# A change to a kernel

A Trainium2 kernel in raw Bass. Each change is traced through the code before it is run; then its result is given, and at the end why.

## The inputs

From the reference program:

~~~python
D_MODEL = 1024
BATCH = 1
SEQ = 256
DEPTH = 1
CTX_LEN = 256
GRID_W = 64
A_HEADS = 4
A_DK = 128
A_DV = 128
A_KW = A_HEADS * A_DK
A_VW = A_HEADS * A_DV
A_CHUNK = 64
B_WIDTH = 512
HYENA_ORDER = 2
HYENA_SHORT = 3
HYENA_EMB = 33
HYENA_BANDS = (HYENA_EMB - 1) // 2
HYENA_FFN = 64
HYENA_FAST_DECAY = 0.3
HYENA_SLOW_DECAY = 1.5
HYENA_TARGET = 1e-2
HYENA_SHIFT = 0.05
HYENA_L1_EPS = 1e-6
D_FF = 2816
N_MOD = 9
RMS_EPS = 1e-6
COL_V = 0
COL_FFW = COL_V + A_VW
COL_FBW = COL_FFW + A_KW
COL_Q = COL_FBW + A_KW
COL_G = COL_Q + A_KW
COL_HY = COL_G + A_VW
COL_MERGE = COL_HY + 3 * B_WIDTH
IN_COLS = COL_MERGE + 2 * D_MODEL
DEPTH_2 = 2
Q_BLOCK = 128
RET_CHUNK = 128
NORM_EPS = 1e-6
DIFF_HEADS = 4
DIFF_HEAD_DIM = 64
DIFF_V_DIM = 2 * DIFF_HEAD_DIM
DIFF_WIDTH = DIFF_HEADS * DIFF_V_DIM
PARTIAL_ROT_DIM = DIFF_HEAD_DIM // 4
PARTIAL_ROPE_THETA = 500000.0
RET_HEADS = 4
RET_KEY_DIM = 128
RET_VAL_DIM = 128
RET_WIDTH = RET_HEADS * RET_VAL_DIM
RET_ROPE_THETA = 10000.0
def setup_inputs(seed=0):
    out = dict(first_inputs(seed))
    for name, value in second_inputs(seed + 1).items():
        if name != "x":
            out[name + "_2"] = value
    return out
def setup_inputs(seed=0):
    import zlib
    import numpy as np
    out = dict(_drawn_inputs(seed))
    spreads = {}
    factors = {'ctx': 7.348,
     'c_ctx': 5.254,
     'hgrn_lb_logits': 8.0,
     'hyena_conv_b': 5.967,
     'hyena_freq1': 4.463,
     'hyena_freq2': 6.006,
     'diff_q_norm_2': 8.0,
     'diff_k_norm_2': 8.0,
     'diff_lam_q2_2': 8.0,
     'diff_subln_2': 5.293,
     'ret_group_norm_2': 7.334,
     'gqa_q_norm_2': 8.0,
     'gqa_k_norm_2': 8.0}
    for name, (base, spread) in spreads.items():
        noise = np.random.default_rng([zlib.crc32(name.encode()), seed]).standard_normal(out[name].shape)
        drawn = base * np.exp(spread * noise) if base else spread * noise
        out[name] = __import__('jax').numpy.asarray(drawn.astype(out[name].dtype))
    for name, factor in factors.items():
        out[name] = (out[name] * factor).astype(out[name].dtype)
    return out
~~~

## The kernel

This version passes the check below. Parts that the changes do not touch are left out, as marked.

~~~python
import math
from contextlib import ExitStack
import numpy as np
import concourse.bass as bass
from concourse import mybir
F32 = mybir.dt.float32
F32R = mybir.dt.float32r
U8 = mybir.dt.uint8
ALU = mybir.AluOpType
ACT = mybir.ActivationFunctionType
AX = mybir.AxisListType.X
ds = bass.ds
P = 128
T = 256
# ... lines 15 to 33 left out
PI_SAFE = 3.1415925
N_MOD, N_WIN = 9 * D // COLS, 6144 // COLS
N_LEAD = 2 * D // COLS
N_REST = N_MOD - N_LEAD
N_UP, N_DOWN, N_BR, N_OUT = DFF // P, DFF // (P * ROWK), 512 // (P * ROWK), D // (P * ROWK)
G_MOD = 0
G_UP1 = G_MOD + N_LEAD
G_DOWN1 = G_UP1 + N_UP
G_WIN = G_DOWN1 + N_DOWN
G_PA = G_WIN + N_WIN
G_PB = G_PA + N_BR
G_OUT1 = G_PB + N_BR
G_UP2 = G_OUT1 + N_OUT
G_DOWN2 = G_UP2 + N_UP
G_LAYER = G_DOWN2 + N_DOWN
N_PROJ, N_MIN, N_MOUT = 30, MLP // COLS, MLP // (P * ROWK)
O_BR = N_PROJ
O_OUT = O_BR + 3 * N_BR
O_MIN = O_OUT + N_OUT
O_MOUT = O_MIN + N_MIN
PER_LAYER = O_MOUT + N_MOUT
PANELS = G_LAYER + LAYERS * PER_LAYER
# ... lines 56 to 62 stand in the diff
R_OUT1 = R_PB + N_BR
R_DOWN2 = R_OUT1 + N_OUT
R_LAYER = R_DOWN2 + N_DOWN
RO_BR = 0
RO_OUT = RO_BR + 3 * N_BR
RO_MOUT = RO_OUT + N_OUT
R_PER_LAYER = RO_MOUT + N_MOUT
assert PER_LAYER % UNROLL == 0 and R_PER_LAYER % 2 == 0
def columns(*sizes):
    out, at = {}, 0
    for name, n in sizes:
        out[name] = (at, n)
        at += n
    return out, at
VEC1, NV1 = columns(("c", 2 * KD), ("mod_b", 72), ("logit0", 8), ("logit1", 8), ("a_norm", 1), ("conv_w", 36),
                    ("conv_b", 12), ("hy_bias", 8), ("final", 8), ("b1", 1), ("fr1", 1), ("b2", 1), ("fr2", 1))
VEC2, NV2 = columns(("attn_norm", 8), ("mlp_norm", 8), ("dq_norm", 1), ("dk_norm", 1), ("gq_norm", 1), ("gk_norm", 1),
                    ("subln", 1), ("ret_gain", 4), ("decay", 8), ("lam_q", 2), ("lam_k", 2), ("lam_init", 1),
# ... lines 81 to 86 stand in the diff
FREQ = np.concatenate([np.arange(0, T, 4), np.arange(2, T, 4), np.arange(1, T, 2)])
def shape_constants():
    f4 = np.float32
    p = np.arange(P)
    mats = {n: np.zeros((P, k), f4) for n, (_, k) in MATS.items()}
    mats["ident"][:] = np.eye(P)
    for r in range(2 * UNROLL):
        mats["fold"][p % 32 == r, r] = 1
    mats["block64"][:] = (p[:, None] // 64 == p[None] // 64)
    mats["after"][:] = p[:, None] > p[None]
    mats["before"][:] = p[:, None] < p[None]
    def rotation(m, base, half):
        for i in range(half):
            m[base + half + i, base + i] = -1
            m[base + i, base + half + i] = 1
    for b in (0, 64):
        rotation(mats["rot_part"], b, 8)
        rotation(mats["rot_axial"], b, 16)
        rotation(mats["rot_axial"], b + 32, 16)
    rotation(mats["rot_ret"], 0, 64)
    pos = np.arange(T, dtype=f4)
    def angles(pos, dim, theta):
        inv = f4(theta) ** (-np.arange(0, dim, 2, dtype=f4) / f4(dim))
        return (pos[:, None] * inv[None, :]).astype(f4)
    tabs = {n: np.zeros((P, k), f4) for n, (_, k) in TABS.items()}
# ... lines 112 to 130 stand in the diff
    tabs["behind"][:] = np.maximum(j - i, 0).reshape(P, -1)
    masks = np.zeros((P, len(LEVELS) + 1, P), f4)
    for n, h in enumerate(LEVELS):
        same = (p[:, None] // (2 * h)) == (p[None] // (2 * h))
        first = (p // h) % 2 == 0
        masks[:, n] = same & (first[:, None] != first[None])
    masks[:, -1] = np.eye(P)
    quarter = D // 4
    omega = (1.0 / (f4(10000.0) ** (np.arange(quarter, dtype=f4) / f4(quarter)))).astype(f4)
    rows = T // 64
    ar = np.arange(rows, dtype=f4)[:, None] * omega
    ac = np.arange(64, dtype=f4)[:, None] * omega
    er = np.concatenate([np.sin(ar), np.cos(ar)], -1)
    ec = np.concatenate([np.sin(ac), np.cos(ac)], -1)
    half = KD // 2
    posemb = np.concatenate([er.T.reshape(half, P, rows).transpose(1, 0, 2).reshape(P, -1),
                             ec.T.reshape(half, P, 64).transpose(1, 0, 2).reshape(P, -1)], 1).astype(f4)
    n = 2 * T
    f = FREQ
    def dft(t):
        w = 2 * np.pi * ((t[:, None] * f[None]) % n) / n
        im = -np.sin(w)
# ... lines 153 to 174 left out
    z = np.concatenate([tt[:, None], np.cos(ang), -np.sin(ang)], -1).astype(f4)
# ... lines 176 to 180 left out
    return {
        "mats": np.concatenate([mats[k] for k in MATS], 1),
        "tabs": np.concatenate([tabs[k] for k in TABS], 1),
# ... lines 184 to 189 left out
def build(nc, stream, xT, ctxT, vec1, vec2, lbrow, hyw, mats, tabs, masks, posemb, hyc, window, zT, spectra, out):
    with ExitStack() as ctx:
# ... lines 192 to 200 left out
        big = sb("big", [P, 50, T])
        bigf = big[:].rearrange("p c t -> p (c t)")
# ... lines 203 to 215 left out
        ps = ctx.enter_context(nc.psum_tensor("ps", [P, 8, 512], F32))
# ... lines 217 to 226 left out
        def chunks(a, n):
            return big[:, a:a + n, :]
# ... lines 229 to 236 left out
        def mt(name):
            a = MATS[name][0]
            return mat[:, a:a + P]
        ident = mt("ident")
# ... lines 241 to 252 left out
        S = W(3072, TT, HEADS, T)
# ... lines 254 to 271 left out
        flb = scol[:, 0:4]
        KF_BANK = (6, 7, 4, 5)
        idft = W(6144, 4, T)
        Kf = W(1024, 2, 4, 512)
        dft = W(9216, TT, 512)
        ZC = (4, 8, 16)
        uT = W(5120, TT, 512)
        ptmp = uT
        Pi = W(0, 2, 512)
        Pf = bigf[:, 44 * T:48 * T].rearrange("p (a b) -> p a b", b=512)
        DQ, DK, GQ, GK, RQ, RK, RG, GT = 0, 4, 8, 12, 14, 18, 22, 26
        tab = W(0, NTABS)
        def tb(name):
            a, n = TABS[name]
            return ws[:, a:a + n]
        VD = W(NTABS, TT, 512)
        VR = W(NTABS + 1024, TT, 512)
        VG = W(NTABS + 2048, TT, P)
        tmpA = NTABS + 2304
        nsq = W(tmpA, 4, T)
        nrs = W(tmpA + 1024, 4, T)
        nrot = W(tmpA + 2048, 4, T)
# ... lines 294 to 303 stand in the diff
        def hid_src(t):
            if t == T:
                return lambda i: big[:, ds(i * ROWK, ROWK), :]
            return lambda i: big[:, ds(i * (2 * ROWK), 2 * ROWK), :].rearrange("p (k b) t -> p k (b t)", b=2)
        def chunk_src(c0):
            return lambda i: big[:, ds(i * ROWK + c0, ROWK), :]
        def halves(x, hh):
            b = x.rearrange("p (n u s) -> p n u s", u=2, s=hh)
            return b[:, :, 0], b[:, :, 1]
        gates = [flatc(MG + 12, 4), flatc(MG + 8, 4)]
        both_keys = W(6144, HEADS * TT * P)
        def block_gates(d, hh):
            if hh == 1:
                return gates[d]
            n = HEADS * TT * P // hh
            at_ = 1024 + 1024 * d + (1024 - 2 * n)
            return ws[:, at_:at_ + n]
        UP = LEVELS[::-1]
        N_SCORE = len(UP) + 3
        key_row = W(5120, HEADS * TT * P)
        def woven(flat, x, n, hh):
            two = flat[:, x * P:x * P + 2 * (HEADS * TT * P + hh)].rearrange("p (u r) -> p u r", u=2)[:, :, 0:n]
            return two.rearrange("p u (b w s) -> p u b w s", w=2, s=hh)[:, :, :, 0].rearrange("p u b s -> p b u s")
        smx = sb("smx", [P, 4, 8])
        Dm = [W(tmpA + 5120, TT, T), W(tmpA + 1024, TT, T), W(tmpA + 1536, TT, T)]
        sD = [W(tmpA + 2048, TT, T), W(tmpA + 2560, TT, T)]
        PLAIN = (DQ, DQ + 2, DK, DK + 2, GQ, GQ + 2, GK, RQ, RQ + 2, RK, RK + 2, RG, RG + 2) + tuple(range(GT, GT + 24, 2))
        N_VALUES, N_HEADS = 5, 16
        K_ORDER = (4, 5, 6, 7, 0, 1, 2, 3)
        XHALVES = ((4, 5), (6, 7), (0, 1), (2, 3))
        squares_of = [bigf[:, 8192 + n * 2048:8192 + (n + 1) * 2048].rearrange("p (b t) -> p b t", t=2 * T) for n in range(2)]
# ... lines 335 to 341 stand in the diff
        ROPE_IN = {9: 0, 11: 1, 13: 2, 14: 3, 15: 4, 17: 5}
        PAIRS = 16
        RET_SCORES, RET_OUT = (2, 4, 6, 8), (3, 5, 7, 9)
        BRANCHES = ((DQ, 0), (RQ, 8), (GQ, 16))
        BRANCH_BANKS = ((4, 5, 0, 1), (2, 3, 6, 7), (4, 5, 0, 1))
        OUT_BANKS = (2, 3, 6, 7)
        BRANCH_AT = (N_BR, N_BR + 1, 2 * N_BR, 2 * N_BR + 1, 0, 1)
        squares_c = W(NTABS, 4, T)
        per = {}
        def lsem(name, n=0):
            s = sem(name)
            per[name] = n
            return s
        landed = [sem(f"landed{i}") for i in range(SLOTS)]
        hi_done = sem("hi_done")
        lo_done = sem("lo_done")
        panel_used = sem("panel_used")
        act_hi = sem("act_hi")
        act_lo = sem("act_lo")
        vec_in = sem("vec_in")
        small_in = sem("small_in")
        v2all_in = sem("v2all_in")
# ... lines 364 to 390 left out
        dve_link = lsem("dve_link", DVE_LINKS)
        act_link = lsem("act_link", ACT_LINKS)
# ... lines 393 to 396 left out
        sums_out = lsem("sums_out", 9)
        sq_done, sum_done, rstd_done = lsem("sq_done", 8), lsem("sum_done", 2), lsem("rstd_done", 2)
        norm_scaled, norm_hi, norm_lo = lsem("norm_scaled", 16), lsem("norm_hi", 16), lsem("norm_lo", 16)
        x_free = lsem("x_free", 2)
        silu_done, hid_done = sem("silu_done"), sem("hid_done")
        res_done = lsem("res_done", 4)
        folded, summed, inv_done, inv_sq = lsem("folded", 2), lsem("summed", 2), lsem("inv_done", 2), sem("inv_sq")
        part_mean, both_logs, final_done = sem("part_mean"), sem("both_logs"), sem("final_done")
        turned_rstd, token_set = lsem("turned_rstd", 1), lsem("token_set", 1)
        xq_done = sem("xq_done")
        win_out = sem("win_out")
        lb_diff, lb_sig, lb_set = sem("lb_diff"), sem("lb_sig"), sem("lb_set")
        cf_done, cln_done, ck_done, csum_done, cdec_done, ckey_done, cst_done, cst_out = (
            sem(n) for n in ("cf_done", "cln_done", "ck_done", "csum_done", "cdec_done", "ckey_done", "cst_done",
                             "cst_out"))
        xf_done, block_done = sem("xf_done"), sem("block_done")
        keys_summed, lv_mul, lv_score, lv_sel = (sem(n) for n in ("keys_summed", "lv_mul", "lv_score", "lv_sel"))
        keys_up, row_set = sem("keys_up"), sem("row_set")
        qe_done, o_done, osq_done, osum_done, orstd_done, oa_done = (
            sem(n) for n in ("qe_done", "o_done", "osq_done", "osum_done", "orstd_done", "oa_done"))
        conv_done, fl_mm, fl_arg, fl_sin, h3_mm, win_mul, abs_done, l1_mm, kf_mm, kf_done = (
            sem(n) for n in ("conv_done", "fl_mm", "fl_arg", "fl_sin", "h3_mm", "win_mul", "abs_done", "l1_mm", "kf_mm",
                             "kf_done"))
        turn_done, uT_done, uf_mm, pf_done, y_mm, z_done = (
            sem(n) for n in ("turn_done", "uT_done", "uf_mm", "pf_done", "y_mm", "z_done"))
        gate_done, gates_added = lsem("gate_done", 6), lsem("gates_added", 2)
        gate1_done = sem("gate1_done")
        gate1_on = sem("gate1_on")
        gate_on = lsem("gate_on", 4)
# ... lines 426 to 432 stand in the diff
        sub_sq, sub_sum, sub_rs, sub_done = (lsem("sub_" + n, 1) for n in ("sq", "sum", "rs", "done"))
        gn_mean, gn_cen, gn_sq, gn_sum, gn_rs, gn_done = (
            lsem("gn_" + n, 1) for n in ("mean", "cen", "sq", "sum", "rs", "done"))
        relu_done, m_done = lsem("relu_done", N_MIN), lsem("m_done", N_MIN)
        layer_done = sem("layer_done")
        def boundary_gain(j):
            if j == 0:
                return lambda k: gains[:, 0, k:k + 1]
            return lambda k: m2(j // 2, ("attn_norm", "mlp_norm")[j % 2], k)
        def at(s, l, c, base=0):
            return l * per[s.name] + (base + c)
        def panel_loop(eng, first, count, body):
            phase = first[1] if isinstance(first, tuple) else first
            g0 = first[0] if isinstance(first, tuple) else first
            if count >= 2 * UNROLL:
                with eng.Fori(0, count // UNROLL) as i:
                    for j in range(UNROLL):
                        body(i * UNROLL + j, g0 + (i * UNROLL + j), (phase + j) % UNROLL)
            else:
                for j in range(count - count % UNROLL):
                    body(j, g0 + j, (phase + j) % UNROLL)
            for j in range(count - count % UNROLL, count):
                body(j, g0 + j, (phase + j) % UNROLL)
        def layer_panel(l, off):
            return (l * PER_LAYER + (G_LAYER + off), G_LAYER + off)
        block = ctx.enter_context(nc.Block())
        @block.sync
        def _(sp):
# ... lines 461 to 509 left out
            for b, (k, _) in enumerate(XHALVES):
# ... lines 511 to 514 left out
        def _(pool):
# ... lines 516 to 562 left out
        def _(dve):
# ... lines 564 to 570 left out
            def lstep(ins):
                link[1] += 1
                ins.then_inc(dve_link, 1)
                dve.wait_ge(dve_link, at(dve_link, link[0], link[1]))
# ... lines 575 to 600 left out
            def norm_step(k, n, src, gain, shift, dst0):
# ... lines 602 to 604 left out
                if k < KD:
                    v.scalar_tensor_tensor(tmp[:, k], src[:, k], gain(k), rstd[:, n % 2], ALU.mult, ALU.mult
# ... lines 607 to 625 left out
            def boundary(j, out0, end, add, next_low):
                gain = boundary_gain(j)
                def lows(b):
                    for k in XHALVES[b]:
                        dve.wait_ge(norm_hi, (5 + j) * KD + 2 * b + XHALVES[b].index(k) + 1)
                        v.scalar_tensor_tensor(xlo[:, k, 0:T], h[:, k], gain(k), xhi[:, k, 0:T].bitcast(F32), ALU.mult,
# ... lines 632 to 832 left out
            for d in range(2):
                for c in range(HEADS):
                    n = 4 * d + c
                    last = v.tensor_scalar(gates[d][:, c * T:(c + 1) * T], big[:, KF[d] + c], scol[:, 24 + n:25 + n],
# ... lines 837 to 891 left out
            def convolve(c0, c1):
                for c in range(c0, c1):
                    src = big[:, HY + c]
                    dst = big[:, ZC[c // 4] + c % 4]
# ... lines 896 to 910 left out
            for o in range(2):
# ... lines 912 to 928 left out
                for c in range(4):
                    if c % 2 == 0:
                        dve.wait_ge(y_mm, 2 * o + c // 2 + 1)
                    z, g = big[:, ZC[0] + c], big[:, ZC[1 + o] + c]
# ... lines 933 to 980 left out
                return add
            residual(6, G_OUT1 + N_OUT, scaled_add(mcolumn(5, 0), 0), lambda: mixed_low(N_OUT))
            norm(4, h, gcol(4), mcolumn(6, 0), 0)
            dve.wait_ge(v2all_in, 16)
            v.tensor_tensor(gains[:, 0], m1("final", 0, KD), m2(0, "attn_norm", 0, KD), ALU.mult).then_inc(final_set, 1)
            up_stage(G_UP2, 1, T)
            dve.wait_ge(hid_done, 2 * KFF)
            row_stage(G_DOWN2, N_DOWN, hid_src(T), R_DOWN2, R_DOWN2, T, begun=True, last=False)
            def down2(b):
                for k in XHALVES[b]:
                    last = v.scalar_tensor_tensor(h[:, k], ps[:, 4 + k // 2, (k % 2) * T:(k % 2 + 1) * T], gcol(7)(k), h[:, k],
                                                  ALU.mult, ALU.add)
                last.then_inc(res_done, 1)
            dve.wait_ge(final_set, 1)
            boundary(0, 9, G_DOWN2 + N_DOWN, down2, lambda: low(G_LAYER, G_LAYER % SLOTS))
            for l in range(LAYERS):
                link[0], link[1] = l, 0
                def low_next(i):
                    low(l * PER_LAYER + (G_LAYER + i + 1), (G_LAYER + i + 1) % SLOTS)
                def head_scale(n):
                    c, w, gain = ROPES[n][:3]
                    dve.wait_ge(rp_rs, at(rp_rs, l, n + 1))
# ... lines 1003 to 1015 stand in the diff
                def evict(i):
                    dve.wait_ge(panel_used, l * PER_LAYER + (G_LAYER + i + 1))
                    out2 = chunks(PLAIN[i - N_VALUES], 2)
                    v.tensor_tensor(out2, ps[:, i % 2].rearrange("p (c t) -> p c t", t=T),
                                    rstd[:, 0].unsqueeze(1).to_broadcast([P, 2, T]), ALU.mult).then_inc(proj_out, 1)
                def first_scales():
                    dve.wait_ge(inv_sq, 1)
                    v.tensor_tensor(nsq[:, 2], ps[:, 7, 0:T], nsq[:, 1], ALU.mult).then_inc(part_mean, 1)
                    dve.wait_ge(both_logs, 1)
                    v.tensor_tensor(rstd[:, 0], rstd[:, 1], nsq[:, 3], ALU.mult).then_inc(inv_done, 1)
                def finish_first():
                    for k in range(KD):
                        last = v.scalar_tensor_tensor(h[:, k], h[:, k], m1("final", k), rstd[:, 1], ALU.mult, ALU.mult)
                    last.then_inc(final_done, 1)
                def lam_parts():
                    v.tensor_tensor(scol[:, 32:34], m2(l, "lam_q", 0, 2), m2(l, "lam_k", 0, 2), ALU.mult).then_inc(lam_mul, 1)
                    v.tensor_tensor(scol[:, 34:35], m2(l, "subln"), m2(l, "one_less"), ALU.mult)
                def lam_whole():
                    dve.wait_ge(lam_exp, at(lam_exp, l, 1))
                    lstep(v.tensor_tensor(scol[:, 36:37], scol[:, 39:40], scol[:, 38:39], ALU.subtract))
                    v.tensor_scalar(scol[:, 40:48], scol[:, 48:56], -1.0, None, ALU.mult)
                    v.tensor_tensor(scol[:, 36:37], scol[:, 36:37], m2(l, "lam_init"), ALU.subtract).then_inc(lam_set, 1)
                    dve.wait_ge(lam_set, at(lam_set, l, 1))
                dve.wait_ge(tab_in, 16)
                def decay(g):
                    arg = Dm[g % 3].rearrange("p u t -> p (u t)")
                    lstep(v.tensor_scalar(arg, tb("ahead"), scol[:, 40 + g:41 + g], None, ALU.mult))
                    v.scalar_tensor_tensor(arg, tb("behind"), scol[:, 44 + g:45 + g], arg, ALU.mult, ALU.add).then_inc(rt_arg, 1)
                for i in range(N_HEADS):
                    if i > N_VALUES:
                        if i == N_VALUES + 1:
# ... lines 1047 to 1069 left out
                def top(n):
                    dve.wait_ge(sc_mm, at(sc_mm, l, n + 1))
                    st = stats(n)
                    lstep(v.tensor_reduce(st[:, 0:2], ps[:, 2:4, 0:T], AX, ALU.max, negate=True))
                    v.tensor_scalar(st[:, 2:4], st[:, 0:2], 0.125, None, ALU.mult).then_inc(sc_max, 1)
                def weights(n):
                    dve.wait_ge(sc_exp, at(sc_exp, l, n + 1))
                    st, e = stats(n), ew[n % 2]
                    lstep(v.reciprocal(st[:, 6:8], st[:, 4:6]))
                    if n < 8:
                        lstep(v.tensor_tensor(st[:, 7:8], st[:, 7:8], scol[:, 36:37], ALU.mult))
                        lstep(v.tensor_scalar(e[:, 0], e[:, 0], st[:, 6:7], None, ALU.mult))
# ... lines 1082 to 1105 left out
                def subln_scale():
                    dve.wait_ge(sub_rs, at(sub_rs, l, 1))
                    v.scalar_tensor_tensor(flatc(DQ, 4), flatc(DQ, 4), scol[:, 34:35], nrs.rearrange("p c t -> p (c t)"),
                                           ALU.mult, ALU.mult).then_inc(sub_done, 1)
                def centre():
                    dve.wait_ge(gn_mean, at(gn_mean, l, 1))
                    for b in range(2):
                        last = v.scalar_tensor_tensor(flatc(RQ + 2 * b, 2), ps[:, 4 + b], -1.0 / P, flatc(RQ + 2 * b, 2),
                                                      ALU.mult, ALU.add)
                    last.then_inc(gn_cen, 1)
                def group_scale():
                    dve.wait_ge(gn_rs, at(gn_rs, l, 1))
                    for g in range(HEADS):
                        last = v.scalar_tensor_tensor(big[:, RQ + g], big[:, RQ + g], m2(l, "ret_gain", g), nrot[:, g],
                                                      ALU.mult, ALU.mult)
                    lstep(last)
# ... lines 1122 to 1147 left out
                v.tensor_tensor(flatc(RQ, 4), flatc(RQ, 4), flatc(RG, 4), ALU.mult).then_inc(gn_done, 1)
# ... lines 1149 to 1170 left out
                def gated_last(b):
# ... lines 1172 to 1175 left out
                    lstep(gated(2, b))
# ... lines 1177 to 1245 left out
        def _(act):
# ... lines 1247 to 1253 left out
            def lstep(ins):
                link[1] += 1
                ins.then_inc(act_link, 1)
                act.wait_ge(act_link, at(act_link, link[0], link[1]))
# ... lines 1258 to 1268 left out
            def boundary(j):
                gain = boundary_gain(j)
                def high(b):
                    act.wait_ge(res_done, 4 * j + b + 1)
                    for k in XHALVES[b]:
                        a.activation(xhi[:, k, 0:T], h[:, k], ACT.Identity, scale=gain(k)).then_inc(norm_hi, 1)
# ... lines 1275 to 1484 left out
            act.dma_start(tab, tabs).then_inc(tab_in, 16)
# ... lines 1486 to 1498 left out
            for l in range(LAYERS):
# ... lines 1500 to 1522 left out
                def head_square(n):
                    act.wait_ge(proj_out, at(proj_out, l, (7, 9, 11, 12)[n] - N_VALUES))
                    c, w = ROPES[n][:2]
                    a.activation(nsq[:, 0:w], chunks(c, w), ACT.Square).then_inc(rp_sq, 1)
                def head_rms(n):
                    w = ROPES[n][1]
                    act.wait_ge(rp_sum, at(rp_sum, l, n + 1))
                    if n:
                        act.wait_ge(rp_n, at(rp_n, l, n))
                    rms(nrs[:, 0:w], ps[:, 2:4].rearrange("p b (c t) -> p (b c) t", t=T)[:, 0:w], 64, 0, lstep
                        ).then_inc(rp_rs, 1)
                for i in range(N_HEADS):
                    if i < N_VALUES:
# ... lines 1536 to 1562 left out
                def attended(p):
                    act.wait_ge(pv_mm, at(pv_mm, l, p + 1))
                    a.activation(big[:, DQ + p if p < 4 else GQ + p - 4], ps[:, 7, 0:T], ACT.Identity
                                 ).then_inc(pv_out, 1)
                def retained(f):
                    act.wait_ge(rt_pv, at(rt_pv, l, f + 1))
                    a.activation(big[:, RQ + f], ps[:, 5, 0:T], ACT.Identity).then_inc(rt_out, 1)
# ... lines 1570 to 1577 left out
                for n in range(PAIRS):
# ... lines 1579 to 1583 left out
                    if n == 11:
                        act.wait_ge(sub_sum, at(sub_sum, l, 1))
                        rms(nrs, ps[:, 4:6].rearrange("p b (c t) -> p (b c) t", t=T), P, 1, lstep).then_inc(sub_rs, 1)
                    if n == 12:
                        act.wait_ge(gn_cen, at(gn_cen, l, 1))
                        a.activation(squares_c, chunks(RQ, 4), ACT.Square).then_inc(gn_sq, 1)
                    if n == 13:
                        act.wait_ge(gn_sum, at(gn_sum, l, 1))
                        rms(nrot, ps[:, 4:6].rearrange("p b (c t) -> p (b c) t", t=T), P, 1, lstep).then_inc(gn_rs, 1)
# ... lines 1593 to 1596 left out
                    if n == PAIRS - 1:
                        act.wait_ge(proj_out, at(proj_out, l, N_PROJ - N_VALUES))
# ... lines 1599 to 1606 left out
                    if n == 9:
                        act.wait_ge(pv_out, at(pv_out, l, 4))
                        a.activation(squares_c, chunks(DQ, 4), ACT.Square).then_inc(sub_sq, 1)
# ... lines 1610 to 1623 left out
                def square(i, g, s):
                    j = (s - mfirst[1]) % UNROLL
                    act.wait_ge(relu_done, at(relu_done, l, 1) + i)
                    a.activation(big[:, ds(i * 2, 2), :].rearrange("p c t -> p (c t)"), rtmp[j % 2], ACT.Square
# ... lines 1628 to 1640 left out
        def _(pe):
            mm = nc.tensor.matmul
            def product(out, w_hi, w_lo, x_hi, x_lo, first, last):
                mm(out, w_hi, x_hi, start=first, stop=False, skip_group_check=True)
                mm(out, w_hi, x_lo, start=False, stop=False, skip_group_check=True)
                return mm(out, w_lo, x_hi, start=False, stop=last, skip_group_check=True)
            def feature_panel(s, outs, x0, t, of=(0, 1)):
                for c in of:
# ... lines 1649 to 1654 left out
            def token_panel(s, outs, x0, n, beside=None):
                for u, out in enumerate(outs):
                    for k in range(KD):
                        x = slice(x0 + u * P, x0 + (u + 1) * P)
                        c = slice(k * COLS, k * COLS + n)
# ... lines 1660 to 1663 left out
            def row_panel(s, r, outs, t, first, last, by_banks=False, beside=None, order=range(KD)):
                for n, j in enumerate(order):
                    out, opens = outs[j]
                    for k in range(ROWK):
                        w = slice(k * D + j * P, k * D + (j + 1) * P)
# ... lines 1669 to 1675 left out
            def streamed(s, outs, x0, t, base, token=False, order=range(KD)):
                for n, k in enumerate(order):
                    pe.wait_ge(norm_lo, base + (n + 1))
                    for c, (out, opens) in enumerate(outs):
                        w = slice(k * COLS, (k + 1) * COLS) if token else slice(k * COLS + c * P, k * COLS + (c + 1) * P)
                        x = slice(x0 + c * P, x0 + (c + 1) * P) if token else slice(x0, x0 + t)
# ... lines 1682 to 1685 left out
            def boundary_sums(j):
                pe.wait_ge(folded, j + 1)
                for n in range(2 if j == 0 else 1):
                    last = mm(ps[:, 6 + n, 0:T], ones[:], squares_of[n][:, 0, 0:T], start=True, stop=True)
                last.then_inc(summed, 1)
            def last_panel(s, outs, t, beside=lambda: None, behind=lambda: None):
                for k in range(KD):
                    for c, (out, opens) in enumerate(outs):
                        w = slice(k * COLS + c * P, k * COLS + (c + 1) * P)
# ... lines 1695 to 1722 left out
            def norm_sum(n, bank, b, sq):
                pe.wait_ge(sq_done, sq)
                for k in (2 * b, 2 * b + 1):
                    x = bigf[:, (n % 2) * 2048 + k * T:(n % 2) * 2048 + (k + 1) * T]
                    last = mm(ps[:, bank, 0:T], ones[:], x, start=k == 0, stop=k == KD - 1, skip_group_check=True)
# ... lines 1728 to 1746 left out
            def halves_of(b):
                return [ps[:, b, 0:T], ps[:, b, T:2 * T]]
            pe.wait_ge(c_silu, 1)
            def mod_product(n, panel):
                i, j = divmod(n, UNROLL)
                at_ = C_AT - 2 * j
                for k in range(KD):
                    q = 32 * (k % 4)
                    last = mm(ps[q:q + 32, mod_bank(i), 0:COLS], cst[:, k, at_:at_ + 32], panel[:, k * COLS:(k + 1) * COLS],
# ... lines 1756 to 1770 left out
            def turn(i):
# ... lines 1772 to 1781 left out
                for c in range(2):
                    last = mm(ps[:, turn_bank(i), 8 * c:8 * c + 8], mrow[:, i % 2, c * P:(c + 1) * P], fold, start=True, stop=True)
                last.then_inc(mod_turned, 1)
            def filter_layer(n):
# ... lines 1786 to 1789 left out
                for q in range(2):
                    r = slice(64 * q, 64 * q + 64)
                    last = mm(ps[r, 5, 0:T], (hw1, hw2)[n][r], (zfeat, h2)[n][r], start=True, stop=True)
                last.then_inc(fl_mm, 1)
            def taps(o, u):
# ... lines 1795 to 1801 left out
                for d in range(2):
                    r = slice(64 * d, 64 * d + 64)
                    last = mm(ps[:, KF_BANK[2 * u + d]], h2[r, u * P:(u + 1) * P], hw3[r, o * 512:(o + 1) * 512], start=True, stop=True)
                last.then_inc(h3_mm, 1)
            def tap_sums(o):
                pe.wait_ge(abs_done, o + 1)
                pe.wait_ge(win_mul, 2 * o + 2)
                for u in range(TT):
                    last = mm(ps[:, 5], ones[:], ksum[:, u * 512:(u + 1) * 512], start=u == 0, stop=u == 1)
                last.then_inc(l1_mm, 1)
            def spectrum(o, ms):
                for m in ms:
# ... lines 1814 to 1820 left out
                    if m % 2 == 0:
                        for q, x in enumerate((keven, kodd)):
                            e = (m + q) * 64
                            last = mm(ps[64 * q:64 * q + 64, bank], fdft[:, e:e + 64], x, start=True, stop=True)
                    else:
                        for u in range(TT):
                            e = 256 + u * 256 + (m // 2) * P
                            last = mm(ps[:, bank], fdft[:, e:e + P], kern[:, 0, u * 512:(u + 1) * 512], start=u == 0, stop=u == 1)
                    last.then_inc(kf_mm, 1)
            def first_sum(n):
                pe.wait_ge(const_set, 3)
                pe.wait_ge(squares_folded, 3 * (n + 1))
                mm(ps[:, 2 + n, 0:T], ones[:], first_squares[n][:, 0:T], start=True, stop=True).then_inc(sum_done, 1)
# ... lines 1834 to 1849 left out
            for i in range(N_UP):
# ... lines 1851 to 1855 left out
                if i == 0:
                    pe.wait_ge(mod_copied, LEAD_GROUPS)
                    for k in range(KD):
                        pe.wait_ge(norm_lo, 2 * (k + 1))
                        for c, out in enumerate(up_out(i)):
                            w = slice(k * COLS + c * P, k * COLS + (c + 1) * P)
# ... lines 1862 to 1892 left out
            def win(i):
# ... lines 1894 to 1898 left out
                if i >= 6:
                    last = feature_panel(s, halves_of(bank), 0, T)
                else:
# ... lines 1902 to 1911 left out
                    else:
                        last = feature_panel(s, halves_of(bank), 0, T)
# ... lines 1914 to 1917 left out
            for d, order in enumerate(("after", "before")):
# ... lines 1919 to 1923 left out
                mm(ps[:, far], mt(order), lgc[:, far], start=True, stop=True)
                mm(ps[:, near], mt(order), lgc[:, near], start=True, stop=False)
                mm(ps[:, near], ones[:], lgc[:, far], start=False, stop=True).then_inc(csum_done, 1)
                win(N_FIRST + 2 * d + 1)
                pe.wait_ge(ckey_done, d + 1)
                for g in range(HEADS):
                    for u in range(TT):
                        last = mm(ps[:, 2 + d, g * P:(g + 1) * P], sc[d][:, u, g * P:(g + 1) * P], Vc[:, u, g * P:(g + 1) * P],
# ... lines 1932 to 1937 left out
            for n in range(N_SCORE):
# ... lines 1939 to 1951 left out
                for x in range(HEADS * TT):
                    g, u = divmod(x, TT)
                    d = n - len(UP) - 1
                    if n < len(UP):
                        last = mm(ps[:, bank + u, g * P:(g + 1) * P], key_row[:, x * P:(x + 1) * P],
                                  woven(ws[:, 7168:], x, P, UP[n]), start=True, stop=True)
                    elif n == len(UP):
                        last = mm(ps[:, bank + u, g * P:(g + 1) * P], both_keys[:, x * P:(x + 1) * P], q[:, x * P:(x + 1) * P],
                                  start=True, stop=True)
                    elif u == d:
                        last = mm(ps[:, bank, g * P:(g + 1) * P], flatc(KF[d], 4)[:, x * P:(x + 1) * P], QG[d][:, 2 * g + 1 - d],
# ... lines 1963 to 1968 left out
            for g in range(HEADS):
                for u in range(TT):
                    mm(halves_of(4 + g // 2)[g % 2], Vx[:, u, g * P:(g + 1) * P], S[:, u, g], start=u == 0 and g % 2 == 0,
                       stop=False, skip_group_check=True)
            pe.wait_ge(qe_done, 1)
            for g in range(HEADS):
                for d in range(2):
                    last = mm(halves_of(4 + g // 2)[g % 2], s0[d][:, g], EMf[d][:, g * T:(g + 1) * T], start=False,
# ... lines 1977 to 1979 left out
            for o in range(2):
                if o == 0:
                    pe.wait_ge(conv_done, 1)
                for c in range(4):
                    if o and c % 2 == 0:
                        pe.wait_ge(z_done, c // 2 + 1)
                    for u in range(TT):
                        last = nc.tensor.transpose(ps[:, u, c * P:(c + 1) * P], big[:, ZC[0] + c, u * P:(u + 1) * P], ident)
                last.then_inc(turn_done, 1)
                if o == 0:
                    pe.wait_ge(osq_done, 1)
                    for g in range(HEADS):
                        last = mm(halves_of(6 + g // 2)[g % 2], ones[:], EMf[0][:, g * T:(g + 1) * T], start=True, stop=True)
                    last.then_inc(osum_done, 1)
                pe.wait_ge(uT_done, o + 1)
                for m in range(4):
                    for u in range(TT):
                        last = mm(ps[:, m], dft[:, u, m * P:(m + 1) * P], uT[:, u], start=u == 0, stop=u == 1)
# ... lines 1998 to 2001 left out
                def inverse(m, c):
                    f = (Pf, Pi)[m // 2][:, m % 2, c * P:(c + 1) * P]
                    return mm(halves_of(6 + c // 2)[c % 2], f, idft[:, m], start=m == 0 and c % 2 == 0, stop=m == 3,
# ... lines 2005 to 2024 left out
            for l in range(LAYERS):
                def turn_rstd():
                    pe.wait_ge(inv_done, 2 * l + 1)
                    for u in range(TT):
                        last = mm(ps[:, 5, 2 * u:2 * u + 2], rstd[0:1, 0, u * P:(u + 1) * P], ones[0:1, 0:2], start=True, stop=True)
                    last.then_inc(turned_rstd, 1)
                def lam_sums():
                    pe.wait_ge(lam_mul, at(lam_mul, l, 1))
                    mm(ps[:, 4, 0:2], ones[:], scol[:, 32:34], start=True, stop=True).then_inc(lam_mm, 1)
                def proj(i):
                    pe.wait_ge(lo_done, l * PER_LAYER + (G_LAYER - N_LEAD + i + 1))
                    if 4 <= i < N_VALUES + 2:
                        pe.wait_ge(value_out, at(value_out, l, i - 3 if i < 6 else i - 1))
                    elif i >= N_VALUES + 2:
                        pe.wait_ge(proj_out, at(proj_out, l, i - 1 - N_VALUES))
                    s, j = (G_LAYER + i) % UNROLL, i if i < 4 else i % 2
                    if i == 0:
                        last = streamed(s, opened(halves_of(j)), 0, COLS, (5 + 2 * l) * KD, token=True, order=K_ORDER)
                    elif i < N_VALUES:
                        n = COLS if i < 4 else P
                        beside = {2: lambda: boundary_sums(0), 3: turn_rstd}.get(i) if l == 0 else None
                        last = token_panel(s, [ps[:, j, 0:n], ps[:, j, COLS:COLS + n]], 0, n, beside)
                    elif i < N_PROJ - 1:
                        last = feature_panel(s, halves_of(j), 0, T)
                    else:
                        last = last_panel(s, opened(halves_of(j)), T)
                    last.then_inc(panel_used, 1)
                def head_sums(n):
                    c, w = ROPES[n][:2]
                    pe.wait_ge(rp_sq, at(rp_sq, l, n + 1))
# ... lines 2055 to 2071 stand in the diff
                        boundary_sums(2 * l)
                    if l and i == 2:
# ... lines 2074 to 2081 stand in the diff
                    if n == 0:
                        pe.wait_ge(rp_done, at(rp_done, l, 2))
                    else:
                        pe.wait_ge(sc_exp, at(sc_exp, l, n))
                    if n == 8:
                        pe.wait_ge(rp_done, at(rp_done, l, 4))
                    hd, u = divmod(n, 2)
                    qc, kc = (DQ + hd, DK + hd) if n < 8 else (GQ + hd - 4, GK + (hd - 4) // 2)
                    for m in range(2):
                        r = slice(64 * m, 64 * m + 64)
                        last = mm(ps[:, 2 + m, 0:T], big[r, qc, u * P:(u + 1) * P], big[r, kc], start=True,
                                  stop=True)
                    last.then_inc(sc_mm, 1)
                def turn_weights(n):
                    pe.wait_ge(sc_w, at(sc_w, l, n + 1))
                    if n >= 1:
                        pe.wait_ge(sc_wT, at(sc_wT, l, n))
                    for x in range(2 if n < 8 else 4):
                        m, k = divmod(x, 2)
                        last = nc.tensor.transpose(ps[:, 6, x * P:(x + 1) * P], ew[n % 2][:, m, k * P:(k + 1) * P], ident)
                    last.then_inc(sc_turn, 1)
                def attend(p):
                    pe.wait_ge(sc_wT, at(sc_wT, l, 2 * p + 2))
                    if p >= 1:
                        pe.wait_ge(pv_out, at(pv_out, l, p))
                    for m in range(1 if p < 4 else 2):
                        for k in range(TT):
# ... lines 2109 to 2113 left out
                            last = mm(out_, val, wT[p % 2][:, m, k], start=k == 0, stop=k == TT - 1)
                    last.then_inc(pv_mm, 1)
                def retention_scores(g):
                    if g == 0:
                        pe.wait_ge(rp_done, at(rp_done, l, len(ROPES)))
                    else:
                        pe.wait_ge(rt_mul, at(rt_mul, l, g))
                    for u in range(TT):
                        last = mm(halves_of(4)[u], big[:, RK + g, u * P:(u + 1) * P], big[:, RQ + g], start=True, stop=True)
                    last.then_inc(rt_mm, 1)
                def retain(f):
# ... lines 2125 to 2127 left out
                    for u in range(TT):
                        last = mm(ps[:, 5, 0:T], VR[:, u, f * P:(f + 1) * P], sD[f % 2][:, u], start=u == 0, stop=u == TT - 1)
                    last.then_inc(rt_pv, 1)
                rl = l * R_PER_LAYER + R_LAYER
                def branch(n, i):
                    off = n * N_BR + i
                    pe.wait_ge(lo_done, layer_panel(l, O_BR + off)[0] - (N_LEAD - 1))
                    pe.wait_ge(act_lo, rl + RO_BR + off + 1)
                    outs = [(halves_of(BRANCH_BANKS[n][j // 2])[j % 2], j % 2 == 0) for j in range(KD)]
                    row_panel((G_LAYER + O_BR + off) % UNROLL, R_LAYER + RO_BR + off, outs, T, i == 0, i == N_BR - 1,
                              n == 2 and i == N_BR - 1).then_inc(panel_used, 1)
                def head_norm_sums(src, signal):
                    for x in range(4):
                        last = mm(halves_of(4 + x // 2)[x % 2], ones[:], src[:, x], start=True, stop=True)
                    last.then_inc(signal, 1)
                scores(0)
                for n in range(PAIRS):
                    i = N_HEADS + n
                    if i < N_PROJ:
                        proj(i)
                    else:
                        if i == N_PROJ:
                            pe.wait_ge(gn_rs, at(gn_rs, l, 1))
                            pe.wait_ge(proj_out, at(proj_out, l, N_PROJ - N_VALUES))
                        branch(0, i - N_PROJ)
# ... lines 2153 to 2160 stand in the diff
                        retention_scores(RET_SCORES.index(n))
                    if n in RET_OUT:
                        retain(RET_OUT.index(n))
                    if n == 10:
                        pe.wait_ge(sub_sq, at(sub_sq, l, 1))
                        pe.wait_ge(rt_out, at(rt_out, l, HEADS))
                        head_norm_sums(squares_c, sub_sum)
                    if n == 11:
                        pe.wait_ge(sub_rs, at(sub_rs, l, 1))
                        head_norm_sums(chunks(RQ, 4), gn_mean)
                    if n == 12:
                        pe.wait_ge(gn_sq, at(gn_sq, l, 1))
                        head_norm_sums(squares_c, gn_sum)
                attend(7)
                pe.wait_ge(pv_out, at(pv_out, l, 8))
                branch(1, 0)
                branch(1, 1)
                pe.wait_ge(gate_done, at(gate_done, l, 1))
                branch(2, 0)
                branch(2, 1)
                outs = [(halves_of(OUT_BANKS[j // 2])[j % 2], j % 2 == 0) for j in range(KD)]
                row_stage(layer_panel(l, O_OUT), N_OUT, rl + RO_OUT, R_LAYER + RO_OUT, outs, T, by_banks=True, order=K_ORDER)
                mfirst = layer_panel(l, O_MIN)
                def up(i, g, s):
# ... lines 2185 to 2187 left out
                    outs = halves_of((s - mfirst[1]) % 4)
# ... lines 2189 to 2231 left out
    at = np.cumsum([0, 512, 512, 512, 512, 512, 512, 512, 512, 128, 128, 3072])
# ... lines 2233 to 2275 left out
~~~

## The check

Each version is built for the chip and then run in the instruction-level simulator with its race detector on. The run must end, and the outputs must be finite and agree with the reference within bounds. A version can fail by a data race, a semaphore race, a deadlock, NaN or inf, wrong values, a read of memory that it has not written, or a refusal by the build. The simulator fills memory that was never written with NaN and refuses most reads of bytes that still belong to an earlier tile.

## Change 1, to the kernel above

~~~diff
--- before.py
+++ after.py
@@ -56,7 +56,7 @@
 REST_FROM = 8
 N_GROUP, LEAD_GROUPS = N_MOD // UNROLL, N_LEAD // UNROLL
 C_AT = 2 * (UNROLL - 1)
-DVE_LINKS, ACT_LINKS = 64, 6
+DVE_LINKS, ACT_LINKS = 68, 6
 R_DOWN1 = 0
 R_PA = R_DOWN1 + N_DOWN
 R_PB = R_PA + N_BR
@@ -81,6 +81,8 @@
                     ("one_less", 1))
 MATS, NMATS = columns(("ident", P), ("block64", P), ("after", P), ("before", P), ("rot_part", P), ("rot_axial", P),
                       ("rot_ret", P), ("fold", 2 * UNROLL))
+SWAP8 = [i ^ 8 if i < 16 else i for i in range(32)]
+SWAP16 = [i ^ 16 for i in range(32)]
 TABS, NTABS = columns(("cos_part", T), ("sin_part", T), ("cos_axial", T), ("sin_axial", T), ("cos_ret", T),
                       ("sin_ret", T), ("ahead", TT * T), ("behind", TT * T))
 HYC, NHYC = columns(("dft", TT * 512), ("fold_dft", 768), ("idft", 4 * T))
@@ -112,19 +114,19 @@
     a = angles(pos, 16, 500000.0)
     tabs["cos_part"][:] = 1
     for b in (0, 64):
-        for h in (0, 8):
+        for h, sign in ((0, -1), (8, 1)):
             tabs["cos_part"][b + h:b + h + 8] = np.cos(a).T
-            tabs["sin_part"][b + h:b + h + 8] = np.sin(a).T
+            tabs["sin_part"][b + h:b + h + 8] = sign * np.sin(a).T
     for off, q in ((0, np.repeat(np.arange(T // 64), 64)), (32, np.tile(np.arange(64), T // 64))):
         a = angles(q.astype(f4), 32, 10000.0)
         for b in (0, 64):
-            for h in (0, 16):
+            for h, sign in ((0, -1), (16, 1)):
                 tabs["cos_axial"][b + off + h:b + off + h + 16] = np.cos(a).T
-                tabs["sin_axial"][b + off + h:b + off + h + 16] = np.sin(a).T
+                tabs["sin_axial"][b + off + h:b + off + h + 16] = sign * np.sin(a).T
     a = angles(pos, 128, 10000.0)
-    for h in (0, 64):
+    for h, sign in ((0, 1), (64, -1)):
         tabs["cos_ret"][h:h + 64] = np.cos(a).T
-        tabs["sin_ret"][h:h + 64] = np.sin(a).T
+        tabs["sin_ret"][h:h + 64] = sign * np.sin(a).T
     j = (np.arange(TT)[None, :, None] * P + p[:, None, None])
     i = np.arange(T)[None, None, :]
     tabs["ahead"][:] = np.maximum(i - j, 0).reshape(P, -1)
@@ -294,10 +296,9 @@
         ew = [W(tmpA, 2, T), W(tmpA + 512, 2, T)]
         wT = [W(tmpA + 3072, 2, TT, T), W(tmpA + 4096, 2, TT, T)]
         rtmp = [W(tmpA, 2 * T), W(tmpA + 512, 2 * T)]
-        ROPES = ((DQ, 4, "dq_norm", "rot_part", "cos_part", "sin_part"), (DK, 4, "dk_norm", "rot_part", "cos_part", "sin_part"),
-                 (GQ, 4, "gq_norm", "rot_axial", "cos_axial", "sin_axial"),
-                 (GK, 2, "gk_norm", "rot_axial", "cos_axial", "sin_axial"),
-                 (RQ, 4, None, "rot_ret", "cos_ret", "sin_ret"), (RK, 4, None, "rot_ret", "cos_ret", "sin_ret"))
+        ROPES = ((DQ, 4, "dq_norm", SWAP8, "cos_part", "sin_part"), (DK, 4, "dk_norm", SWAP8, "cos_part", "sin_part"),
+                 (GQ, 4, "gq_norm", SWAP16, "cos_axial", "sin_axial"), (GK, 2, "gk_norm", SWAP16, "cos_axial", "sin_axial"),
+                 (RQ, 4, None, None, "cos_ret", "sin_ret"), (RK, 4, None, None, "cos_ret", "sin_ret"))
         def hid_chunk(i, t):
             w = t // T
             return big[:, ds(i * w, w), :].rearrange("p c t -> p (c t)")
@@ -335,7 +336,6 @@
         N_FIRST = 8
         BESIDE = tuple(range(N_FIRST + 7, N_WIN - 2))
         SUM_AFTER = {7: 0, 9: 1, 11: 2, 12: 3}
-        ROT_AFTER = {8: (0, 0), 10: (1, 0), 12: (2, 0), 13: (3, 0), 14: (4, 14), 16: (5, 16)}
         SQUARE_AFTER = {6: 0, 8: 1, 10: 2, 11: 3}
         RMS_AFTER = SUM_AFTER
         SCALE_IN = {8: 0, 10: 1, 12: 2, 13: 3}
@@ -426,7 +426,7 @@
         proj_out, value_out = lsem("proj_out", N_PROJ - N_VALUES), lsem("value_out", N_VALUES)
         lam_mul, lam_mm, lam_exp, lam_set = (lsem("lam_" + n, 1) for n in ("mul", "mm", "exp", "set"))
         rp_sq, rp_sum, rp_rs = (lsem("rp_" + n, 4) for n in ("sq", "sum", "rs"))
-        rp_n, rp_rot, rp_done = lsem("rp_n", 4), lsem("rp_rot", 6), lsem("rp_done", 6)
+        rp_n, rp_done = lsem("rp_n", 4), lsem("rp_done", 6)
         sc_mm, sc_max, sc_exp, sc_w, sc_turn, sc_wT = (lsem("sc_" + n, 16) for n in ("mm", "max", "exp", "w", "turn", "wT"))
         pv_mm, pv_out = lsem("pv_mm", 8), lsem("pv_out", 8)
         rt_arg, rt_dec, rt_mm, rt_mul, rt_pv, rt_out = (lsem("rt_" + n, 4) for n in ("arg", "dec", "mm", "mul", "pv", "out"))
@@ -1003,13 +1003,22 @@
                     v.scalar_tensor_tensor(flatc(c, w), flatc(c, w), m2(l, gain), nrs[:, 0:w].rearrange("p c t -> p (c t)"),
                                            ALU.mult, ALU.mult).then_inc(rp_n, 1)
                 def head_rope(n):
-                    c, w, _, _, cs_, sn = ROPES[n]
+                    c, w, gain, swap, cs_, sn = ROPES[n]
                     x = chunks(c, w)
-                    dve.wait_ge(rp_rot, at(rp_rot, l, n + 1))
+                    if gain:
+                        dve.wait_ge(rp_n, at(rp_n, l, n + 1))
+                    else:
+                        dve.wait_ge(proj_out, at(proj_out, l, (14, 16)[n - 4] - N_VALUES))
+                    if n:
+                        dve.wait_ge(rp_done, at(rp_done, l, n))
                     def wide(name):
                         return tb(name).unsqueeze(1).to_broadcast([P, w, T])
-                    v.tensor_tensor(nrot[:, 0:w], ps[:, 4:6].rearrange("p b (c t) -> p (b c) t", t=T)[:, 0:w], wide(sn),
-                                    ALU.mult)
+                    if swap:
+                        lstep(v.stream_shuffle(nrot[:, 0:w], x, swap))
+                        v.tensor_tensor(nrot[:, 0:w], nrot[:, 0:w], wide(sn), ALU.mult)
+                    else:
+                        for to, of in ((slice(64, 128), slice(0, 64)), (slice(0, 64), slice(64, 128))):
+                            v.tensor_tensor(nrot[to, 0:w], x[of], wide(sn)[of], ALU.mult)
                     lstep(v.tensor_tensor(x, x, wide(cs_), ALU.mult))
                     v.tensor_tensor(flatc(c, w), flatc(c, w), nrot[:, 0:w].rearrange("p c t -> p (c t)"), ALU.add
                                     ).then_inc(rp_done, 1)
@@ -2055,17 +2064,6 @@
                     for x in range(w):
                         last = mm(halves_of(2 + x // 2)[x % 2], mt("block64"), nsq[:, x], start=True, stop=True)
                     last.then_inc(rp_sum, 1)
-                def head_rotate(n, out):
-                    c, w, gain, rot = ROPES[n][:4]
-                    if gain:
-                        pe.wait_ge(rp_n, at(rp_n, l, n + 1))
-                    else:
-                        pe.wait_ge(proj_out, at(proj_out, l, out - N_VALUES))
-                    if n:
-                        pe.wait_ge(rp_done, at(rp_done, l, n))
-                    for x in range(w):
-                        last = mm(halves_of(4 + x // 2)[x % 2], mt(rot), big[:, c + x], start=True, stop=True)
-                    last.then_inc(rp_rot, 1)
                 for i in range(N_HEADS):
                     proj(i)
                     if l and i == 1:
@@ -2074,8 +2072,6 @@
                         turn_rstd()
                     if i == 3:
                         lam_sums()
-                    if i in ROT_AFTER:
-                        head_rotate(*ROT_AFTER[i])
                     if i in SUM_AFTER:
                         head_sums(SUM_AFTER[i])
                 def scores(n):
@@ -2153,8 +2149,6 @@
                     if n + 1 < PAIRS:
                         scores(n + 1)
                     turn_weights(n)
-                    if i in ROT_AFTER:
-                        head_rotate(*ROT_AFTER[i])
                     if n % 2 and n > 1:
                         attend(n // 2 - 1)
                     if n in RET_SCORES:
~~~

### Trace

1. The hunks, in order.
- `DVE_LINKS` goes from 64 to 68, the per-layer stride of `dve_link`.
- `SWAP8` and `SWAP16` are new 32-entry partition masks.
- `sin_part`, `sin_axial` and `sin_ret` get a sign per half.
- `ROPES[n][3]` holds a mask or `None` in place of a matrix name.
- `ROT_AFTER` and the semaphore `rp_rot` are removed.
- DVE `head_rope` waits on `rp_n`, `proj_out` and `rp_done`, and fills `nrot` from SBUF instead of `ps[:, 4:6]`.
- PE `head_rotate` and its two call sites go, with their waits and their writes to banks 4 and 5.

2. Link count. `head_rope` runs for n = 0..5. `swap` is a non-empty list for n = 0..3 and `None` for 4 and 5, so four `lstep` calls are added per layer. 64 + 4 = 68 matches the constant, and layer 1 starts at 68.

3. Values. `rotation` sets `m[base+half+i, base+i] = -1` and `m[base+i, base+half+i] = 1`. The matmul gives `m.T @ x`, so the low half is −x[high] and the high half is +x[low].
- Partial: lane i < 8 takes x[i+8] with sign −1, lanes 8..15 take x[i−8] with +1. The same mask also swaps lanes 32..47 and 96..111, where `sin_part` is 0, so nothing is added.
- Axial: `i ^ 16` in every quadrant, with signs −1 at h = 0 and +1 at h = 16.
- Retention: the table is indexed by `of`, so `nrot[64:128] = x[0:64] * (+sin)` and `nrot[0:64] = x[64:128] * (−sin)`.
Both masks are their own inverse, so the direction of the mask does not matter. The three rotations equal the old ones.

4. Operands. All are SBUF on VectorE. In the retention branch both inputs start at partition `of`, which satisfies the rule in the Trainium skill, "VectorE: DVE Perf Modes", that two SBUF inputs start in the same quadrant. The output starts 64 partitions away. Whether the builder accepts that, or a 3-D `stream_shuffle`, the Trainium skill does not say; this stays open. No memory is added.

5. The moved waits. `ROPE_IN = {9: 0, 11: 1, 13: 2, 14: 3, 15: 4, 17: 5}`. For n = 0..3 the wait `rp_n >= n+1` needs `head_scale(n)`, issued at `SCALE_IN` steps 8, 10, 12, 13, each one step earlier on DVE. For n = 4, `proj_out >= 9` needs `evict(13)`: `PLAIN[8] = RQ + 2`, and `evict(i)` gives count i − 4. For n = 5, count 11 is `evict(15)`, `RK + 2`. `head_scale(2)` and `head_scale(3)` need `proj_out` 6 and 7 through `head_square`, so `evict(i)` is issued around step i+1, and both counts are reachable by steps 15 and 17. The loop lines that place the calls are left out. `rp_done >= n` is the earlier rope on the same queue. Each semaphore has one incrementing engine, so no ambiguous count arises.

6. Same-engine hazards on `nrot` and `x`. The shuffle is followed by its `lstep`, so the multiply reads finished data. The final add reads `nrot` after the `lstep` on the cos multiply, the arrangement of the old code. The next rope overwrites `nrot` only after `rp_done >= n`. In the retention branch `x[of]` is read and then `x` is overwritten by the next DVE instruction without a wait. That is a write after a read in one queue, and the Trainium skill, "PSUM — Partial Sum Buffer", calls the VectorE queue strict FIFO; it does not promise completion order, so this is a lesser doubt.

7. Who else depended on the removed PE waits? PE lost `rp_n >= 1..4`, `proj_out >= 9, 11` and `rp_done >= 1..5`. The `proj_out` counts are implied by `proj(i)`, which waits `proj_out >= i - 6`. `scores` waits `rp_done` 2 and 4 itself, and `retention_scores(0)` waits 6. Banks 2 and 3: `head_sums(n)` waits `rp_sq >= n+1`, and ACT issues `head_square(n)` (steps 6, 8, 10, 11) around `head_rms` (steps 7, 9, 11, 12). For n = 1 and 2 the square follows the earlier `rms`, whose last part increments `rp_rs` with no printed ACT wait. Did `rp_n` on PE order this?

8. Running PE by hand in the old code: step 7 `head_sums(0)`; step 8 `head_rotate(0)` waits `rp_n >= 1`; step 9 `head_sums(1)`; step 10 waits `rp_n >= 2`; step 11 `head_sums(2)`; step 12 `head_rotate(2)` waits `rp_n >= 3`, and only then `head_sums(3)`, since the `ROT_AFTER` test stands before the `SUM_AFTER` test. `rp_n >= n` implies `rp_rs >= n`, so each `head_sums(n)` overwrote `ps[:, 2:4]` after `head_rms(n-1)` had read it.

9. The new code. For n = 1 and 2, `rms` receives `lstep`, so ACT has waited for an inner instruction of `rms(n-1)` before `head_square(n)`; and `rp_sq`, raised by `head_square(n)`, a later ACT compute instruction, carries the order. The body of `rms` is left out. For n = 3 both `SQUARE_AFTER[11] = 3` and `RMS_AFTER[11] = 2` fall in ACT step 11. `head_square(3)` writes `nsq[:, 0:2]`, which `head_sums(2)` reads, and its only wait is `proj_out >= 7`, from `evict(11)`, which waits for `proj(11)` alone. PE issues `head_sums(2)` after `proj(11)`. So the passing kernel must order the square after `rp_sum >= 3`, and the printed ACT wait for that stands in `head_rms(2)`. The square therefore follows `head_rms(2)` and its `lstep`. The suspicion of step 7 is thus answered; a PSUM-reading first activation linked to a second is what the arguments of the unprinted `rms` indicate.

10. Banks 4 and 5. Writes to them are removed, not added. `retention_scores(0)` writes bank 4 after `rp_done >= 6`, and the earlier user is `lam_sums`, read on ACT before `lam_exp`, which DVE waits for in `lam_whole`. `retain` writes bank 5 after the bank's reader of `turned_rstd`, many `value_out` waits earlier.

11. Aliases of `nrot`. It covers `tmpA + 2048..3072`, as do `sD[0]` and `sD[1]`. These are written by DVE after `rt_mm`, which follows `rp_done >= 6`. In the next layer the shuffle writes `nrot` after `rp_n >= 1`, which follows `rp_rs`, `rp_sum` and thus PE's earlier `retain` matmuls and ACT's `gn_rs` chain through `group_scale`. `x` is overwritten after `rp_n`, which follows `rp_sq`, ACT's read of it. `nrot` is written over all 128 partitions before its read.

12. Weighing. Counts, signs and moved waits agree. No fault is certain. The riskiest new access is the shuffle's write and the multiply's read of `nrot`, closed by `dve.wait_ge(rp_done, ...)` and `lstep(v.stream_shuffle(...))`. Possible faults, in rank: a refusal of the shifted output or the shuffle shape. The forecast is a pass.

Verdict before the run: it passes the check (chance of passing: 69 in 100).

### Result

The version failed with a data race.

~~~text
RaceCondition: Single-core race (core 0)
WRITE(big) without proper synchronization with prior op READ(big) which is DVE instruction #716, but this WRITE is only synchronized with DVE instructions through #712.
Prior Instruction I-2142 : DVE TensorTensor wait:S[rp_done]>=4 out=[dt.float32@ws_set+703232:[[10880, 64], [1, 1024]]] in=[dt.float32@big_set+3584:[[12800, 64], [1, 1024]], dt.float32@ws_set+1280:[[10880, 64], [0, 4], [1, 256]]] op=AluOpType.mult 
Current Instruction I-2144 : DVE TensorTensor out=[dt.float32@big_set+3584:[[12800, 128], [1, 1024]]] in=[dt.float32@big_set+3584:[[12800, 128], [1, 1024]], dt.float32@ws_set+1024:[[10880, 128], [0, 4], [1, 256]]] op=AluOpType.mult  update:S[dve_link]++1
~~~

## Trying a fix

Step 6 found this fault and called it lesser. For n = 4, I-2142 reads chunk 14 (`RQ`, offset 3584) and I-2144 overwrites it, synchronised only through #712, short of #716. `RK` shares the slip. A link after the second half-multiply covers both reads; two more links make 70.

~~~diff
--- before.py
+++ after.py
@@ -57,5 +57,5 @@
 N_GROUP, LEAD_GROUPS = N_MOD // UNROLL, N_LEAD // UNROLL
 C_AT = 2 * (UNROLL - 1)
-DVE_LINKS, ACT_LINKS = 68, 6
+DVE_LINKS, ACT_LINKS = 70, 6
 R_DOWN1 = 0
 R_PA = R_DOWN1 + N_DOWN
@@ -1019,5 +1019,6 @@
                     else:
                         for to, of in ((slice(64, 128), slice(0, 64)), (slice(0, 64), slice(64, 128))):
-                            v.tensor_tensor(nrot[to, 0:w], x[of], wide(sn)[of], ALU.mult)
+                            last = v.tensor_tensor(nrot[to, 0:w], x[of], wide(sn)[of], ALU.mult)
+                        lstep(last)
                     lstep(v.tensor_tensor(x, x, wide(cs_), ALU.mult))
                     v.tensor_tensor(flatc(c, w), flatc(c, w), nrot[:, 0:w].rearrange("p c t -> p (c t)"), ALU.add
~~~

`lstep(last)` makes VectorE wait for the second half-multiply, and the queue order covers the first, as in `group_scale`, before the cosine multiply writes `x`. The branch runs for n = 4 and 5, so 64 + 4 + 2 = 70 links per layer keeps layer 1 aligned. The wait is on the engine's own earlier instruction, so it adds no cycle. A second race hidden later, in banks 4 and 5 or in layer 1, is the remaining risk; a pass is likely. Chance of passing: 85 in 100.

The patched version passed the check.

The run confirms that the race on `big` is gone and that 70 links fit both layers; the patched version was not run on a chip. The patch cures the fault: one `lstep(last)` orders both half-reads before the overwrite, for `RQ` and `RK`. That `RK` would also have failed was not shown by a run of its own. The 64 links of the kernel before the change rest partly on calls, in lines left out, of the functions that hold an `lstep`; the calls of `head_rope` are left out too.

## Why change 1 failed

The deciding rule comes from the message: the race detector does not count VectorE queue order for a write after a read; it asks that a completion wait or an explicit drain cover the read before the overwrite. Before the change PE's `head_rotate` read `x`, and DVE waited on `rp_rot`.

By the model in the Trainium skill, "VectorE: DVE Perf Modes", the cosine multiply is held until earlier Vector instructions finish, since its inputs start in quadrant 0 after a read starting at partition 64. Likely only the checker objects; that is a model, not run on a chip.

The trace in hindsight. Step 6 conceded that FIFO "does not promise completion order", yet did not ask whether the detector accepts a same-queue write after a read. The diff showed the asymmetry: the `swap` branch puts an `lstep` between its read of `x` and the overwrite, the `else` branch puts none. Step 12 left the doubt out of its ranking and called the shuffle's write and the multiply's read of `nrot` the riskiest new access; its forecast of a pass was wrong.

Step 11's "`x` is overwritten after `rp_n`" holds only for n = 0..3. The other suspicions, banks 2 and 3 and a refusal of the shuffle or the shifted output, concern lines the patched version keeps; its check reported neither.

To carry over. When a read moves from another engine onto the engine that next overwrites the buffer, check in every branch that a semaphore wait on that read or on a later compute instruction of its queue, or an explicit drain, stands before the overwrite; this race detector did not accept VectorE queue order for a write after a read.
